# A change to a kernel

A Trainium2 kernel in raw Bass. Each change is traced through the code before it is run; then its result is given, and at the end why.

## The inputs

From the reference program:

~~~python
D_MODEL = 1024
BATCH = 1
SEQ = 512
DEPTH = 2
N_A = DEPTH // 2
N_B = DEPTH - N_A
HG_DK = 128
HG_HEADS = D_MODEL // HG_DK
HG_DV = D_MODEL // HG_HEADS
HG_WIDTH = HG_HEADS * HG_DK
HG_VWIDTH = HG_HEADS * HG_DV
HG_CHUNK = 64
ATT_HD = 64
ATT_QH = D_MODEL // ATT_HD
ATT_KVH = 4
ATT_G = ATT_QH // ATT_KVH
WINDOW = 128
FFN_HIDDEN = -(-8 * D_MODEL // (3 * 256)) * 256
PLE_DIM = 256
DEEPNORM_ALPHA = (2.0 * DEPTH) ** 0.25
DEEPNORM_BETA = (8.0 * DEPTH) ** -0.25
LN_EPS = 1e-5
RMS_EPS = 1e-6
kernel_name = 'yoco_hgrn2_swa_sink_alibi_deepnorm'
_drawn_inputs = setup_inputs
def setup_inputs(seed: int = 0) -> dict:
    key = jax.random.key(seed)
    ks = jax.random.split(key, 24)
    D = D_MODEL
    nrm = lambda k, shape, scale: jax.random.normal(k, shape, jnp.float32) * scale
    kvd = ATT_KVH * ATT_HD
    qd = ATT_QH * ATT_HD
    return {
        'x': nrm(ks[0], (BATCH, SEQ, D), 1.0),
        'p': nrm(ks[1], (DEPTH, BATCH, SEQ, PLE_DIM), 1.0),
        'a_w_in': jnp.concatenate([
            nrm(ks[2], (N_A, D, 2 * HG_WIDTH), D ** -0.5),
            nrm(ks[3], (N_A, D, HG_VWIDTH), D ** -0.5 * DEEPNORM_BETA),
            nrm(ks[4], (N_A, D, HG_VWIDTH), D ** -0.5)], axis=-1),
        'a_lower_bound': nrm(ks[5], (N_A + 1, HG_WIDTH), 0.5),
        'a_norm_gain': 1.0 + nrm(ks[6], (N_A, HG_DV), 0.05),
        'a_w_out': nrm(ks[7], (N_A, HG_VWIDTH, D), HG_VWIDTH ** -0.5 * DEEPNORM_BETA),
        'kv_w': jnp.concatenate([
            nrm(ks[8], (D, kvd), D ** -0.5),
            nrm(ks[9], (D, kvd), D ** -0.5 * DEEPNORM_BETA)], axis=-1),
        'kv_b': nrm(ks[10], (2 * kvd,), 0.02),
        'b_w_q': nrm(ks[11], (N_B, D, qd), D ** -0.5),
        'b_b_q': nrm(ks[12], (N_B, qd), 0.02),
        'b_sinks': nrm(ks[13], (N_B, ATT_QH), 1.0),
        'b_w_out': nrm(ks[14], (N_B, qd, D), qd ** -0.5 * DEEPNORM_BETA),
        'b_b_out': nrm(ks[15], (N_B, D), 0.02),
        'ffn_w_gate_up': nrm(ks[16], (DEPTH, D, 2 * FFN_HIDDEN), D ** -0.5),
        'ffn_w_down': nrm(ks[17], (DEPTH, FFN_HIDDEN, D), FFN_HIDDEN ** -0.5 * DEEPNORM_BETA),
        'ple_w_up': nrm(ks[18], (DEPTH, PLE_DIM, D), PLE_DIM ** -0.5 * DEEPNORM_BETA),
        'ple_w_gate': nrm(ks[19], (DEPTH, D, D), D ** -0.5),
        'ple_b_gate': nrm(ks[20], (DEPTH, D), 0.02),
        'ln_gain': 1.0 + nrm(ks[21], (DEPTH, 3, D), 0.05),
        'ln_bias': nrm(ks[22], (DEPTH, 3, D), 0.02),
    }
def setup_inputs(seed=0):
    import zlib
    import numpy as np
    out = dict(_drawn_inputs(seed))
    spreads = {}
    factors = {'a_lower_bound': 4.652,
     'a_norm_gain': 5.055,
     'kv_b': 8.0,
     'b_b_q': 64.0,
     'b_sinks': 7.24,
     'b_b_out': 4.05,
     'ple_b_gate': 27.74}
    for name, (base, spread) in spreads.items():
        noise = np.random.default_rng([zlib.crc32(name.encode()), seed]).standard_normal(out[name].shape)
        drawn = base * np.exp(spread * noise) if base else spread * noise
        out[name] = __import__('jax').numpy.asarray(drawn.astype(out[name].dtype))
    for name, factor in factors.items():
        out[name] = (out[name] * factor).astype(out[name].dtype)
    return out
~~~

## The kernel

This version passes the check below. Parts that the changes do not touch are left out, as marked.

~~~python
from contextlib import ExitStack
import concourse.bass as bass
from concourse import mybir
F32 = mybir.dt.float32
F32R = mybir.dt.float32r
BF16 = mybir.dt.bfloat16
U16 = mybir.dt.uint16
ALU = mybir.AluOpType
ACT = mybir.ActivationFunctionType
AX_X = mybir.AxisListType.X
P = 128
def yoco_trunk(nc, x_in, p_in, a_w_in, a_lb, a_gain, a_w_out, kv_w, kv_b, w_q, b_q, sinks, w_o, b_o,
               w_gu, w_dn, w_up, w_gate, b_gate, ln_g, ln_b, out):
    S, D = x_in.shape[1:]
    NT = D // P
# ... lines 16 to 24 left out
    LAYERS = w_gu.shape[0]
    ALPHA = (2.0 * LAYERS) ** 0.25
# ... lines 27 to 32 left out
    HALF = S // 2
# ... lines 34 to 43 left out
    R_GU, R_DN, R_PLE = [], [], []
    for layer in range(LAYERS):
# ... lines 46 to 51 left out
        R_DN.append([])
        for n in PARTS:
            R_GU[layer].append(at)
            R_DN[layer].append(at + n // 2)
# ... lines 56 to 60 left out
    with ExitStack() as ctx:
        def sb(name, shape, dt=F32):
            return ctx.enter_context(nc.sbuf_tensor(name, shape, dt))
        def sem(name):
            return ctx.enter_context(nc.semaphore(name))
        bank = ctx.enter_context(nc.psum_tensor("bank", [P, 8, S], F32))
        x = sb("x", [P, NT, S])
        x_hi = sb("x_hi", [P, NT, S], F32R)
        x_lo = sb("x_lo", [P, NT, S], F32R)
# ... lines 70 to 80 left out
        vec = sb("vec", [P, 160])
# ... lines 82 to 115 left out
        sum_y, sum_sq, mean, mean_sq, var, rstd = (carve(S) for _ in range(6))
        out_rows = arena[:, 0:TT * D].rearrange("p (t d) -> p t d", t=TT)
        C_G, C_B = 0, LAYERS * 3 * NT
        C_KV = 2 * LAYERS * 3 * NT
        C_BQ = C_KV + 2 * KVD // P
        C_BO = C_BQ + NT
        N_A = C_BO + NT
        C_PG = N_A
        C_LB = C_PG + LAYERS * NT
        C_NG = C_LB + 2 * NT
        N_ALL = C_NG + 1
        w_landed = [sem(f"w_landed{s}") for s in range(4)]
        up_landed = [sem(f"up_landed{s}") for s in range(4)]
        w_hi_ready, w_lo_ready = sem("w_hi_ready"), sem("w_lo_ready")
        unit_done = sem("unit_done")
        bank_free = [sem("bank_free0"), sem("bank_free1")]
        rows_landed = [sem("rows_landed0"), sem("rows_landed1")]
        vecs_landed, sink_landed = sem("vecs_landed"), sem("sink_landed")
        p_landed = [sem("p_landed0"), sem("p_landed1")]
        consts, masks, far_ready = sem("consts"), sem("masks"), sem("far_ready")
        turned, turn_read = sem("turned"), sem("turn_read")
# ... lines 137 to 142 stand in the diff
        kd0_r, kd_r, qd_r, tot_r = (sem(n) for n in ("kdec_begun", "kdec_ready", "qdec_ready", "totals"))
        pe_vtr, vrow_r, pe_diag, pe_lvl, a_r = (sem(n) for n in
                                                ("v_turned", "v_rows", "diag_done", "level_done", "a_ready"))
        pe_kt, kt_r, pe_ds, st_r, pe_o = (sem(n) for n in
                                          ("k_turned", "k_rows", "state_terms", "states", "o_done"))
        osq_r, orow_r, pe_ms, rms_r, oinv_r, on_r, og_r, oh_r = (
            sem(n) for n in ("o_squared", "o_copied", "o_mean_sq", "o_rms_r", "o_inv_r", "o_normed", "o_gated", "o_hi"))
        silu_r = [sem(f"silu{i}") for i in range(LAYERS)]
        hhi_r = [sem(f"hidden_hi{i}") for i in range(LAYERS)]
        gate_r = sem("ple_gate")
        biased = sem("ao_biased")
        y_r, sq_done, sumy_r, sumsq_r = (sem(n) for n in ("y_ready", "y_squared", "sum_y_r", "sum_sq_r"))
        stat_mm, mean_r, msq_r, var_r, std_r, rstd_r = (
            sem(n) for n in ("stat_mm", "mean_r", "mean_sq_r", "var_r", "std_r", "rstd_r"))
        cen_r, nrm_r = sem("centred"), sem("normed")
        half_done = sem("half_done")
        q_ok = sem("query_tile")
        up_r = sem("ple_last_product")
        k_w, k_ok, v_w, v_turn, v_ok = (sem(n) for n in ("k_biased", "k_both", "v_biased", "v_turned_b", "v_ok"))
        s_done, sc_r, mx_r, nmx_r, exp_r, den_r, rden_r, p_r = (
            sem(n) for n in ("scores_done", "scores_r", "max_r", "neg_max_r", "exp_r", "den_r", "rden_r", "p_r"))
        t_done, pta_r, ptb_r, pv_done, ohi_r = (sem(n) for n in ("p_turned", "pt_a", "pt_b", "pv_done", "att_hi"))
        fin_t, fin_c, stored = sem("out_turned"), sem("out_copied"), sem("stored")
# ... lines 166 to 168 left out
        def x_before(n):
            return NT + 2 * NT * n
        def bank_of(hf, u):
            return u if hf == 0 else 2 + u
        def half(hf):
            return slice(hf * HALF, (hf + 1) * HALF)
        def f32(ap):
            return ap.bitcast(F32)
# ... lines 177 to 184 left out
        def _(sp):
# ... lines 186 to 193 left out
            def square(r, w):
                for i in range(2):
                    for s in range(4):
                        load(r + i, s // 2, s % 2, tile_of(w, (4 * i + s) * P, 0, NT), NT)
# ... lines 198 to 213 left out
            square(R_WO, a_w_out[0])
            for layer in range(LAYERS):
                if layer == 1:
                    for s in range(4):
                        load(R_KV, s // 2, s % 2, tile_of(kv_w, s * P, 0, NT), NT)
                    square(R_Q, w_q[0])
                    square(R_AO, w_o[0])
# ... lines 221 to 224 left out
                for part, n in enumerate(PARTS):
                    with sp.Fori(0, n // 2) as i:
                        for s in range(4):
                            col = (s % 2) * F + (j0 + s // 2) * P
                            load(R_GU[layer][part] + i, s // 2, s % 2,
                                 tile_of(w_gu[layer], i * (2 * P) + col, 0, NT), NT)
                    for i in range(2):
                        for s in range(4):
                            load(R_DN[layer][part] + i, s // 2, s % 2,
# ... lines 234 to 247 left out
        def _(pool):
# ... lines 249 to 269 left out
            def head(h):
                pool.wait_ge(k_r, h + 1)
                if not isinstance(h, int):
                    pool.wait_ge(pe_kt, h)
                    pool.wait_ge(st_r, 3 * h)
                for l in range(LEVELS):
                    if l == 0:
                        pool.wait_ge(f_r, h + 1)
                    else:
                        pool.wait_ge(tot_r, LEVELS * h + l)
                    pair = tot[l].rearrange("p (b two) -> p b two", two=2)
                    pool.tensor_tensor(tot[l + 1], pair[:, :, 0], pair[:, :, 1], ALU.mult).then_inc(tot_r, 1)
                    if l == 0:
                        pool.tensor_copy(k_dec, k_raw).then_inc(kd0_r, 1)
            head(0)
            with pool.Fori(1, HEADS) as h:
                head(h)
            def centre(n):
                for hf in range(2):
                    pool.wait_ge(mean_r, 2 * n + hf + 1)
# ... lines 290 to 297 stand in the diff
                    d = dist.rearrange("p (b s) -> p b s", b=TT)
                    pool.iota(dist, pattern=[[0, TT], [-1, 2 * WIN]], base=WIN, channel_multiplier=1,
                              allow_small_or_imprecise_dtypes=True).then_inc(far_ready, 1)
                    pool.wait_ge(far_ready, 2)
                    pool.affine_select(out=dist, in_=dist, compare_op=ALU.is_ge, fill=FAR, base=WIN,
                                       pattern=[[0, TT], [-1, 2 * WIN]], channel_multiplier=1
                                       ).then_inc(far_ready, 1)
                    pool.wait_ge(far_ready, 3)
                    pool.affine_select(out=dist, in_=dist, compare_op=ALU.is_ge, fill=FAR, base=-1,
                                       pattern=[[0, TT], [1, 2 * WIN]], channel_multiplier=-1
                                       ).then_inc(far_ready, 1)
                    pool.wait_ge(far_ready, 4)
                    pool.memset(d[:, 0, 0:WIN], FAR).then_inc(far_ready, 1)
        @block.scalar
        def _(act):
            def split_unit_hi(r, s, kt):
                act.wait_ge(w_landed[s], 16 * (r + 1))
                act.activation(w_hi[:, s, 0:kt * P], w_raw[:, s, 0:kt * P], ACT.Copy).then_inc(w_hi_ready, 1)
            def split_hi(r, par, kt):
                for u in range(2):
# ... lines 318 to 324 left out
                    act.activation(w_hi[:, s, 0:kt * P], w_raw[:, s, 0:kt * P], ACT.Copy).then_inc(w_hi_ready, 1)
            act.dma_start(vec_rows[0:C_B, 0, :], ln_g.rearrange("l c (t p) -> (l c t) p", p=P)
                         ).then_inc(vecs_landed, 16)
            act.dma_start(vec_rows[C_B:C_KV, 0, :], ln_b.rearrange("l c (t p) -> (l c t) p", p=P)
# ... lines 329 to 339 left out
            for k in range(NT):
                act.wait_ge(turned, k + 1)
                act.activation(x[:, k, :], bank[:, 4 + k % 4, :], ACT.Copy).then_inc(x_f32, 1)
                act.activation(x_hi[:, k, :], bank[:, 4 + k % 4, :], ACT.Copy).then_inc(x_hi_ready, 1)
# ... lines 344 to 347 left out
            def embedding_hi(layer):
                for k in range(PT):
                    act.wait_ge(turned, 1 + NT + PT * layer + k + 1)
                    act.activation(pe_hi[:, k, :], bank[:, 4 + k, :], ACT.Copy).then_inc(p_hi_ready, 1)
            def project(i):
# ... lines 353 to 355 left out
                act.activation(s_n, bank[:, 1, :], ACT.Sigmoid, scale=-1.0).then_inc(sn_r, 1)
            def project_vg(i):
                act.wait_ge(unit_done, 4 * i + 4)
                act.activation(v_t, bank[:, 2, :], ACT.Copy).then_inc(vt_r, 1)
                act.activation(s_g, bank[:, 3, :], ACT.Sigmoid).then_inc(sg_r, 1)
            def keys(h):
                act.wait_ge(pe_kt, h + 1)
                act.activation(kd_row[:, :, :], bank[:, 6, 0:3 * P].rearrange("p (c k) -> p c k", c=3), ACT.Copy
                               ).then_inc(kt_r, 1)
            def readout(h):
                act.wait_ge(pe_o, h + 1)
                act.activation(o_sq, bank[:, 6, :], ACT.Square).then_inc(osq_r, 1)
                act.activation(o_row, bank[:, 6, :], ACT.Copy).then_inc(orow_r, 1)
                act.wait_ge(pe_ms, h + 1)
                act.activation(o_rms, bank[:, 7, :], ACT.Sqrt, bias=eps_rms).then_inc(rms_r, 1)
            def mixed(h):
                act.wait_ge(og_r, h + 1)
                act.activation(mid_hi[:, bass.ds(h, 1), :].rearrange("p a s -> p (a s)"), o_g, ACT.Copy
                               ).then_inc(oh_r, 1)
            eps_rms = vec[:, N_ALL:N_ALL + 1]
# ... lines 376 to 397 left out
            mixed(HEADS - 2)
            keys(HEADS - 1)
            readout(HEADS - 1)
            mixed(HEADS - 1)
            def squares(n, i, par):
                for u in range(2):
                    j = 4 * i + 2 * par + u
                    act.wait_ge(y_r, 10 * n + j + 1)
                    if j >= 2:
                        act.wait_ge(sumsq_r, 7 * n + max(1, j - 2))
                    act.activation(sq[u], x[:, j, :], ACT.Square).then_inc(sq_done, 1)
            def norm(n, r, next_kt, take=None):
                def square(hf, u):
                    if take is not None:
                        take(hf, u)
                    at_ = half(hf)
                    act.wait_ge(y_r, 10 * n + 5 + 2 * hf + u)
# ... lines 415 to 450 stand in the diff
                        split_hi(r0 + i, 1, kt)
                    take(i, 0)
                    split_hi(r0 + i + 1, 0, kt if i < n - 1 else next_kt)
                    take(i, 1)
            def last_rounds(r, kt, next_kt, take):
                take(0, 0)
                split_hi(r + 1, 0, kt)
                take(0, 1)
                split_hi(r + 1, 1, kt)
                take(1, 0)
                if next_kt is not None:
                    split_hi(r + 2, 0, next_kt)
            def hidden(layer, part, i, par):
                r = R_GU[layer][part] + i
                n = sum(PARTS[:part]) + 2 * i + par
                act.wait_ge(unit_done, 4 * r + 2 * par + 2)
                act.activation(act_t[par], bank[:, 2 * par, :], ACT.Silu).then_inc(silu_r[layer], 1)
                act.wait_ge(bank_free[par], freed(r + 1))
                act.activation(mid_hi[:, bass.ds(2 * i + par, 1), :].rearrange("p a s -> p (a s)"), hid[par],
                               ACT.Copy).then_inc(hhi_r[layer], 1)
            def last_pair(to, hf, u, r, n, func, bias):
# ... lines 472 to 475 left out
                return act.activation(to[:, half(hf)], bank[:, bank_of(hf, u), 0:HALF], func, bias=bias)
            def gate(layer, i, par):
# ... lines 478 to 480 left out
                for u in range(2):
# ... lines 482 to 484 left out
                    act.activation(act_t[u], bank[:, 2 * par + u, :], ACT.Sigmoid, bias=vec[:, c:c + 1]
# ... lines 486 to 488 left out
            for layer in range(LAYERS):
                if layer == 1:
                    act.wait_ge(unit_done, 4 * R_KV + 2)
                    act.wait_ge(far_ready, 1)
                    for u in range(2):
                        for side in range(2):
                            at_ = slice(HD * side, HD * side + HD)
                            ins = act.activation(k_pad[at_, 2 * u + side, WIN:], bank[at_, u, :], ACT.Identity,
                                                 bias=vec[at_, C_KV + u:C_KV + u + 1])
# ... lines 498 to 500 left out
                    for u in range(2):
                        act.activation(v_cols[:, u, :], bank[:, 2 + u, :], ACT.Identity,
                                       bias=vec[:, C_KV + 2 + u:C_KV + 3 + u]
                                       ).then_inc(bank_free[1] if u else v_w, 1)
                    split_hi(R_Q, 1, NT)
                    for n in range(QH + 4):
                        if n >= 5 and n % 2:
                            t = (n - 5) // 2
                            act.wait_ge(pv_done, 2 * t + 2)
                            act.activation(mid_hi[:, t, :], bank[:, 6, :], ACT.Copy).then_inc(ohi_r, 1)
                        if 3 <= n < QH + 3:
# ... lines 512 to 515 left out
                            act.activation(turned_to, bank[:, 4, :], ACT.Copy).then_inc(pta_r, 1)
                        if n < QH:
                            b, at_ = n % 2, scores[n % 3]
                            act.wait_ge(nmx_r, n + 1)
                            act.activation(stat[:, b, 3, :], stat[:, b, 1, :], ACT.Exp, bias=sink[:, n:n + 1])
                            for blk in range(TT):
                                ins = act.activation(at_[:, blk, :], at_[:, blk, :], ACT.Exp,
                                                     bias=stat[:, b, 1, blk:blk + 1],
                                                     accum_out=stat[:, b, 2, blk:blk + 1])
                            ins.then_inc(exp_r, 1)
                        if 1 <= n <= QH:
# ... lines 527 to 529 left out
                            for blk in range(TT):
                                ins = act.activation(at_[:, blk, :], at_[:, blk, :], ACT.Copy,
                                                     scale=stat[:, c, 4, blk:blk + 1])
# ... lines 533 to 537 left out
                    def bias_out(i, par):
                        for u in range(2):
# ... lines 540 to 543 left out
                            act.activation(act_t[u], bank[:, 2 * par + u if j else 7, :], ACT.Identity,
                                           bias=vec[:, C_BO + j:C_BO + j + 1]).then_inc(biased, 1)
                    def bias_last(hf, u):
# ... lines 547 to 549 left out
                        last_pair(act_t[u % 2], hf, u, R_AO + 1, 3, ACT.Identity, vec[:, c:c + 1]
# ... lines 551 to 562 left out
                for part, n in enumerate(PARTS):
                    r = R_GU[layer][part]
                    def gate_up(i, next_kt):
                        hidden(layer, part, i, 0)
                        split_hi(r + i + 1, 0, next_kt)
                        hidden(layer, part, i, 1)
                        split_hi(r + i + 1, 1, next_kt)
                    if part:
# ... lines 571 to 574 left out
                    if part < len(PARTS) - 1:
                        rounds(R_DN[layer][part], 2, n, NT, lambda i, par: None)
                r = R_DN[layer][-1] + 1
# ... lines 578 to 582 left out
                def gate_last(hf, u):
# ... lines 584 to 586 left out
                    last_pair(act_t[u % 2], hf, u, R_PLE[layer] + 1, 3 * layer + 2, ACT.Sigmoid, vec[:, c:c + 1]
# ... lines 588 to 592 left out
        def _(dve):
            def split_unit_lo(r, s, kt):
                dve.wait_ge(w_hi_ready, 4 * r + s + 1)
                dve.tensor_tensor(w_lo[:, s, 0:kt * P], w_raw[:, s, 0:kt * P], f32(w_hi[:, s, 0:kt * P]),
                                  ALU.subtract).then_inc(w_lo_ready, 1)
# ... lines 598 to 600 left out
            dve.memset(vec[:, N_ALL:N_ALL + 1], 1e-6)
            for k in range(NT):
                dve.wait_ge(x_f32, k + 1)
                dve.wait_ge(x_hi_ready, k + 1)
                dve.tensor_tensor(x_lo[:, k, :], x[:, k, :], f32(x_hi[:, k, :]), ALU.subtract).then_inc(x_ready, 1)
# ... lines 606 to 608 left out
            dve.tensor_copy(vec[:, 0:N_A], bank[:, 4, 0:N_A])
            dve.tensor_copy(vec[:, N_A:N_ALL], bank[:, 4, P:P + N_ALL - N_A]).then_inc(turn_read, 1)
            dve.wait_ge(turn_read, 1)
            dve.tensor_tensor(lbs[:, 2, :], vec[:, C_LB:C_LB + NT], vec[:, C_LB + NT:C_LB + 2 * NT], ALU.subtract
                              ).then_inc(lb_ready, 1)
            dve.wait_ge(lb_ready, 2)
            dve.tensor_scalar(lbs[:, 1, :], lbs[:, 0, :], -1.0, 1.0, ALU.mult, ALU.add).then_inc(lb_ready, 1)
            def embedding_lo(layer):
                for k in range(PT):
                    dve.wait_ge(p_hi_ready, PT * layer + k + 1)
                    dve.tensor_tensor(pe_lo[:, k, :], bank[:, 4 + k, :], f32(pe_hi[:, k, :]), ALU.subtract
                                      ).then_inc(p_lo_ready, 1)
            dve.memset(a_mat, 0.0).then_inc(a_r, 1)
            def project(i):
                dve.wait_ge(sq_r, i + 1)
                dve.scalar_tensor_tensor(q_t, bank[:, 0, :], QSCALE, s_q, ALU.mult, ALU.mult).then_inc(q_r, 1)
                dve.wait_ge(sf_r, i + 1)
                dve.tensor_scalar(f_t, s_f, lbs[:, 1, bass.ds(i, 1)], lbs[:, 0, bass.ds(i, 1)], ALU.mult, ALU.add
                                  ).then_inc(f_r, 1)
                dve.wait_ge(sn_r, i + 1)
                dve.tensor_scalar(k_raw, s_n, lbs[:, 1, bass.ds(i, 1)], None, ALU.mult).then_inc(k_r, 1)
            def gate_of(i):
                dve.wait_ge(sg_r, i + 1)
                dve.tensor_tensor(g_t, bank[:, 3, :], s_g, ALU.mult).then_inc(g_r, 1)
            def query(i):
                dve.wait_ge(q_r, i + 1)
                dve.wait_ge(f_r, i + 1)
                dve.tensor_tensor(q_dec, q_t, f_t, ALU.mult).then_inc(qd_r, 1)
            def scores_of(h, read_before):
# ... lines 638 to 641 left out
                for l in range(LEVELS):
# ... lines 643 to 648 left out
                    dve.tensor_tensor(second(q_dec, l), second(q_dec, l), totals(l, 0), ALU.mult).then_inc(qd_r, 1)
                    dve.tensor_tensor(first(k_dec, l), first(k_dec, l), totals(l, 1), ALU.mult).then_inc(kd_r, 1)
# ... lines 651 to 657 left out
            def states(h):
# ... lines 659 to 662 left out
                for c in (1, 2):
                    dve.wait_ge(st_r, 3 * h + c)
                    dve.scalar_tensor_tensor(state[:, c, :], state[:, c - 1, :], tot[LEVELS][:, c:c + 1],
                                             term[:, c, :], ALU.mult, ALU.add).then_inc(st_r, 1)
            def gated(h):
                dve.wait_ge(orow_r, h + 1)
                dve.wait_ge(g_r, h + 1)
                dve.scalar_tensor_tensor(o_n, o_row, vec[:, C_NG:C_NG + 1], g_t, ALU.mult, ALU.mult
                                         ).then_inc(on_r, 1)
            def readout(h, piece):
# ... lines 673 to 677 left out
                elif piece == 5:
                    dve.wait_ge(oinv_r, 4 * h + 4)
                    dve.wait_ge(on_r, h + 1)
                    dve.tensor_tensor(o_g, o_n, o_inv, ALU.mult).then_inc(og_r, 1)
                elif piece == 6:
                    dve.wait_ge(oh_r, h + 1)
                    at_ = bass.ds(h, 1)
                    dve.tensor_tensor(mid_lo[:, at_, :].rearrange("p a s -> p (a s)"), o_g,
                                      f32(mid_hi[:, at_, :]).rearrange("p a s -> p (a s)"), ALU.subtract
# ... lines 687 to 716 left out
            def sums(n, i, par):
                pp = 2 * i + par
                dve.wait_ge(y_r, 10 * n + 2 * pp + 2)
                if pp == 0:
                    dve.tensor_tensor(sum_y, x[:, 0, :], x[:, 1, :], ALU.add).then_inc(sumy_r, 1)
                    dve.wait_ge(sq_done, 10 * n + 2)
                    dve.tensor_tensor(sum_sq, sq[0], sq[1], ALU.add).then_inc(sumsq_r, 1)
                else:
                    for j in (2 * pp, 2 * pp + 1):
                        dve.wait_ge(sumy_r, 7 * n + j - 1)
                        dve.tensor_tensor(sum_y, sum_y, x[:, j, :], ALU.add).then_inc(sumy_r, 1)
                    for j in (2 * pp, 2 * pp + 1):
                        dve.wait_ge(sq_done, 10 * n + j + 1)
                        dve.wait_ge(sumsq_r, 7 * n + j - 1)
                        dve.tensor_tensor(sum_sq, sum_sq, sq[j % 2], ALU.add).then_inc(sumsq_r, 1)
            def sums_half(n, hf):
                at_ = half(hf)
                dve.wait_ge(y_r, 10 * n + 7 + 2 * hf)
                dve.wait_ge(sumy_r, 7 * n + 5 + hf)
                dve.tensor_tensor(sum_y[:, at_], sum_y[:, at_], x[:, NT - 2, at_], ALU.add).then_inc(sumy_r, 1)
                dve.wait_ge(sq_done, 10 * n + 7 + 2 * hf)
                dve.wait_ge(sumsq_r, 7 * n + 5 + hf)
                dve.tensor_tensor(sum_sq[:, at_], sum_sq[:, at_], sq[0][:, at_], ALU.add).then_inc(sumsq_r, 1)
# ... lines 740 to 749 stand in the diff
                    dve.wait_ge(var_r, 4 * n + 2 * hf + 1)
                    dve.tensor_scalar(var[:, at_], var[:, at_], 0.0, 1e-5, ALU.max, ALU.add).then_inc(var_r, 1)
                def invert(hf):
                    dve.wait_ge(std_r, 2 * n + hf + 1)
                    dve.reciprocal(rstd[:, half(hf)], rstd[:, half(hf)]).then_inc(rstd_r, 1)
# ... lines 755 to 772 stand in the diff
                take(1, 3)
                free_bank(1)
# ... lines 775 to 782 stand in the diff
                low(0, NT - 1)
                for k in range(1, NT):
                    scale(1, k)
                    low(1, k - 1)
                    if k == 4 and next_kt is not None:
                        split_lo(r + 1, 1, next_kt)
                low(1, NT - 1)
            def rounds(r0, n, kt, next_kt, take):
                for i in range(n):
                    if i:
                        split_lo(r0 + i, 1, kt)
                    take(i, 0)
                    split_lo(r0 + i + 1, 0, kt if i < n - 1 else next_kt)
                    take(i, 1)
            def last_rounds(r, kt, next_kt, take):
                take(0, 0)
                split_lo(r + 1, 0, kt)
                take(0, 1)
                split_lo(r + 1, 1, kt)
# ... lines 802 to 813 stand in the diff
                            ins.then_inc(y_r, 1)
                    if not final:
                        ins.then_inc(bank_free[par], 1)
                    else:
                        sums(n, i, par)
                        free_bank(par)
                return take
            def add_half(n, r, scale):
                def take(hf, u):
                    if hf == 0:
                        dve.wait_ge(half_done, 2 * n + u - 1)
                    else:
                        dve.wait_ge(unit_done, 4 * r + u + 1)
                    at_ = x[:, NT // 2 + u, half(hf)]
                    dve.scalar_tensor_tensor(at_, at_, scale, bank[:, bank_of(hf, u), 0:HALF],
                                             ALU.mult, ALU.add).then_inc(y_r, 1)
                return take
            def hidden(layer, part, i, par):
                r = R_GU[layer][part] + i
                n = sum(PARTS[:part]) + 2 * i + par
                dve.wait_ge(silu_r[layer], n + 1)
                dve.tensor_tensor(hid[par], bank[:, 2 * par + 1, :], act_t[par], ALU.mult
# ... lines 836 to 838 left out
                dve.tensor_tensor(mid_lo[:, at_, :].rearrange("p a s -> p (a s)"), hid[par],
                                  f32(mid_hi[:, at_, :]).rearrange("p a s -> p (a s)"), ALU.subtract
                                  ).then_inc(mid_ready, 1)
            last_rounds(R_WO, NT, NT, add_to_stream(0, R_WO, ALPHA, True))
            norm(0, R_WO + 1, NT, add_half(0, R_WO + 1, ALPHA))
            for layer in range(LAYERS):
                if layer == 1:
# ... lines 846 to 854 left out
                    def query_tile(j):
                        dve.wait_ge(unit_done, 4 * R_Q + j + 1)
                        dve.tensor_scalar(q_s[j % 2], bank[:, 7, :], vec[:, C_BQ + j:C_BQ + j + 1], ASCALE,
                                          ALU.add, ALU.mult).then_inc(q_ok, 1)
# ... lines 859 to 867 left out
                    for n in range(QH + 4):
# ... lines 869 to 875 left out
                        if n < QH:
# ... lines 877 to 880 left out
                            dve.scalar_tensor_tensor(scores[n % 3].rearrange("p b s -> p (b s)"), dist, -slope,
                                                     bank[:, 2 * b:2 * b + 2, :].rearrange("p a s -> p (a s)"),
                                                     ALU.mult, ALU.add).then_inc(sc_r, 1)
# ... lines 884 to 886 left out
                            dve.tensor_scalar(stat[:, b, 1, :], stat[:, b, 0, :], sink[:, n:n + 1], -1.0,
                                              ALU.max, ALU.mult).then_inc(nmx_r, 1)
                        if 1 <= n <= QH:
                            m, c = n - 1, (n - 1) % 2
                            dve.wait_ge(exp_r, m + 1)
                            dve.tensor_tensor(stat[:, c, 3, :], stat[:, c, 3, :], stat[:, c, 2, :], ALU.add
                                              ).then_inc(den_r, 1)
                            dve.wait_ge(den_r, m + 1)
                            dve.reciprocal(stat[:, c, 4, :], stat[:, c, 3, :]).then_inc(rden_r, 1)
                        if n - 1 in SPLIT_AT:
                            split_unit_lo(R_Q + SPLIT_AT[n - 1] // 4, SPLIT_AT[n - 1] % 4, NT)
                        if n >= 5 and n % 2:
                            t = (n - 5) // 2
                            dve.wait_ge(ohi_r, t + 1)
                            dve.tensor_tensor(mid_lo[:, t, :], bank[:, 6, :], f32(mid_hi[:, t, :]),
                                              ALU.subtract).then_inc(mid_ready, 1)
                        if n % 2 and (n + 3) // 2 < NT:
                            query_tile((n + 3) // 2)
                    def project_out(i, par):
# ... lines 906 to 917 stand in the diff
                    split_lo(R_AO + 1, 0, NT)
                    project_out(0, 0)
                    project_out(0, 1)
                    split_lo(R_AO + 1, 1, NT)
                    embedding_lo(1)
                    project_out(1, 0)
                    split_lo(R_AO + 2, 0, NT)
                    norm(3, R_AO + 1, NT, project_last)
                for part, n in enumerate(PARTS):
                    r = R_GU[layer][part]
                    def gate_up(i, next_kt):
                        hidden(layer, part, i, 0)
                        split_lo(r + i + 1, 0, next_kt)
                        hidden(layer, part, i, 1)
                        split_lo(r + i + 1, 1, next_kt)
                    if part:
                        split_lo(r, 1, NT)
                    with dve.Fori(0, n // 2 - 1) as i:
                        gate_up(i, NT)
# ... lines 937 to 943 stand in the diff
                def embed(i, par):
                    for u in range(2):
                        dve.wait_ge(gate_r, 10 * layer + 4 * i + 2 * par + u + 1)
                        ins = dve.tensor_tensor(hid[u], bank[:, 4 + u, :], act_t[u], ALU.mult)
                    ins.then_inc(bank_free[par], 1)
# ... lines 949 to 954 stand in the diff
                def embed_last(hf, u):
                    at_ = half(hf)
                    dve.wait_ge(gate_r, 10 * layer + 5 + 2 * hf + u)
# ... lines 958 to 963 stand in the diff
                last_rounds(R_PLE[layer], KMAX, next_kt, embed)
                norm(3 * layer + 2, R_PLE[layer] + 1, next_kt, embed_last)
            for n, (t, side) in enumerate(RESULT):
                dve.wait_ge(fin_t, n // 2 + 1)
                dve.tensor_copy(out_rows[:, t, side * S:(side + 1) * S], bank[:, 2 * t + side, :]
                                ).then_inc(fin_c, 1)
        @block.tensor
        def _(pe):
            def product(to, s, k, hi, lo, start, stop):
                cols = slice(k * P, (k + 1) * P)
                pe.matmul(to, w_hi[:, s, cols], hi, start=start, stop=False)
                pe.matmul(to, w_hi[:, s, cols], lo, start=False, stop=False)
                return pe.matmul(to, w_lo[:, s, cols], hi, start=False, stop=stop)
            def free(r, par, taken=None):
                if isinstance(taken, tuple):
                    pe.wait_ge(*taken)
                elif taken is not None:
# ... lines 981 to 983 left out
            def pair(r, par, kt, hi, lo, ready, base, also=None, taken=None, ks=None):
                for k in range(kt) if ks is None else ks:
                    if k == 0:
                        free(r, par, taken)
                    if ready is not None:
# ... lines 989 to 996 left out
                    if also is not None:
                        also(k)
            def opening(r, n, up=None):
                free(r, 0)
                for hf in range(2):
                    for k in range(NT):
                        pe.wait_ge(x_ready, x_before(n) + NT * hf + k + 1)
                        for s in range(2):
                            if k == 0 and hf == 0:
                                pe.wait_ge(w_lo_ready, 4 * r + s + 1)
                            ins = product(bank[:, s, half(hf)], s, k, x_hi[:, k, half(hf)], x_lo[:, k, half(hf)],
                                          k == 0, k == NT - 1)
                            if up is None and hf and k == NT - 1:
# ... lines 1010 to 1014 left out
            def statistics(n, hf):
                at_, to = half(hf), bank[:, 6 + hf, :]
                pe.wait_ge(sumy_r, 7 * n + 6 + hf)
                pe.matmul(to[:, 0:HALF], ones_d[:, :], sum_y[:, at_], start=True, stop=False)
                pe.wait_ge(y_r, 10 * n + 8 + 2 * hf)
                pe.matmul(to[:, 0:HALF], ones_d[:, :], x[:, NT - 1, at_], start=False, stop=True)
                pe.wait_ge(sumsq_r, 7 * n + 6 + hf)
                pe.matmul(to[:, HALF:S], ones_d[:, :], sum_sq[:, at_], start=True, stop=False)
                pe.wait_ge(sq_done, 10 * n + 8 + 2 * hf)
                pe.matmul(to[:, HALF:S], ones_d[:, :], sq[1][:, at_], start=False, stop=True
                          ).then_inc(stat_mm, 1)
            def closing(r, kt, hi, lo, n, up=False):
                free(r, 1)
                for hf in range(2):
                    if hf:
                        pe.wait_ge(bank_free[0], freed(r + 1))
                    for u in (2, 3):
                        pe.wait_ge(w_lo_ready, 4 * r + u + 1)
                        to = bank[:, bank_of(hf, u), :]
                        for k in range(kt):
                            ins = product(to[:, 0:HALF], u, k, hi[:, k, half(hf)], lo[:, k, half(hf)],
# ... lines 1036 to 1038 left out
                        if up:
                            ins = up_product(to[:, HALF:S], u, half(hf))
# ... lines 1041 to 1053 left out
            pair(0, 0, NT, x_hi, x_lo, x_ready, 0, ks=range(4))
# ... lines 1055 to 1121 left out
            pair(0, 0, NT, x_hi, x_lo, x_ready, 0, ks=range(4, NT))
            pair(0, 1, NT, x_hi, x_lo, x_ready, 0)
# ... lines 1124 to 1127 left out
            with pe.Fori(1, HEADS) as i:
                h = i - 1
                pair(i, 0, NT, x_hi, x_lo, None, 0, lambda k: recur(h, k), k_r)
                pair(i, 1, NT, x_hi, x_lo, None, 0, lambda k: recur(h, NT + k), g_r)
# ... lines 1132 to 1140 left out
            def rounds(r0, n, kt, hi, lo, ready, base):
                if n:
                    with pe.Fori(r0, r0 + n) as r:
# ... lines 1144 to 1147 left out
            for layer in range(LAYERS):
                if layer == 1:
                    opening(R_KV, 2)
                    pair(R_KV, 1, NT, x_hi, x_lo, None, 0)
                    def query_tile(j, ks):
                        for k in ks:
# ... lines 1154 to 1157 left out
                            ins = product(bank[:, 7, :], j % 4, k, x_hi[:, k, :], x_lo[:, k, :],
# ... lines 1159 to 1243 left out
                for part, n in enumerate(PARTS):
                    r = R_GU[layer][part]
                    if part == 0:
                        opening(r, 3 * layer)
                        pair(r, 1, NT, x_hi, x_lo, None, 0)
                    rounds(r + (part == 0), n // 2 - (part == 0), NT, x_hi, x_lo, None, 0)
                    r, base = R_DN[layer][part], M_GU[layer][part]
                    if part < len(PARTS) - 1:
# ... lines 1252 to 1255 left out
                        closing(r + 1, n, mid_hi, mid_lo, 3 * layer + 1)
                n = 3 * layer + 2
                for pp in range(NT // 2 - 1):
                    r, par = R_PLE[layer] + pp // 2, pp % 2
                    if pp == 0:
                        opening(r, n - 1, up=True)
                        pe.wait_ge(p_lo_ready, PT * (layer + 1))
                    else:
                        free(r, par)
                        for k in range(NT):
                            for s in (2 * par, 2 * par + 1):
                                if k == 0:
                                    pe.wait_ge(w_lo_ready, 4 * r + s + 1)
                                product(bank[:, s, :], s, k, x_hi[:, k, :], x_lo[:, k, :], k == 0, k == NT - 1)
                        pe.wait_ge(bank_free[1 - par], freed(r + par))
                    for u in range(2):
                        up_product(bank[:, 4 + u, :], 2 * par + u, slice(0, S)).then_inc(unit_done, 1)
# ... lines 1273 to 1279 stand in the diff
                    if k % 4 == 3:
                        ins.then_inc(fin_t, 1)
_INS = ['x', 'p', 'a_w_in', 'a_lower_bound', 'a_norm_gain', 'a_w_out', 'kv_w', 'kv_b', 'b_w_q', 'b_b_q', 'b_sinks',
        'b_w_out', 'b_b_out', 'ffn_w_gate_up', 'ffn_w_down', 'ple_w_up', 'ple_w_gate', 'ple_b_gate', 'ln_gain',
        'ln_bias']
def kernel(**inputs):
    import numpy as _np
    import concourse.bacc as _bacc
    from concourse import mybir as _mybir
    from concourse.bass_utils import run_bass_kernel_spmd as _run
    nc = _bacc.Bacc("TRN2", target_bir_lowering=False, num_devices=1)
    arrays, args = {}, []
    for name in _INS:
        a = _np.ascontiguousarray(inputs[name])
        arrays[f"in_{name}_dram"] = a
        args.append(nc.dram_tensor(f"in_{name}_dram", a.shape, _mybir.dt.from_np(a.dtype), kind="ExternalInput").ap())
    shape = inputs['x'].shape
# ... lines 1297 to 1300 left out
~~~

## The check

Each version is built for the chip and then run in the instruction-level simulator with its race detector on. The run must end, and the outputs must be finite and agree with the reference within bounds. A version can fail by a data race, a semaphore race, a deadlock, NaN or inf, wrong values, a read of memory that it has not written, or a refusal by the build. The simulator fills memory that was never written with NaN and refuses most reads of bytes that still belong to an earlier tile.

## Change 1, to the kernel above

~~~diff
--- before.py
+++ after.py
@@ -137,6 +137,7 @@
         lb_ready = sem("lb_ready")
         p_hi_ready, p_lo_ready = sem("p_hi_ready"), sem("p_lo_ready")
         x_f32, x_hi_ready, x_ready = sem("x_f32"), sem("x_hi_ready"), sem("x_ready")
+        x_kept = sem("x_kept")
         mid_ready = sem("mid_ready")
         sq_r, sf_r, sn_r, sg_r, vt_r = (sem(n) for n in ("sig_q", "sig_f", "sig_n", "sig_g", "v_copied"))
         q_r, f_r, k_r, g_r = (sem(n) for n in ("q_ready", "forget_ready", "k_ready", "gate_ready"))
@@ -290,8 +291,16 @@
                     for k in range(NT):
                         pool.tensor_tensor(x[:, k, half(hf)], x[:, k, half(hf)], mean[:, half(hf)], ALU.subtract
                                            ).then_inc(cen_r, 1)
+            def keep(n):
+                for k in range(NT):
+                    c = C_B + NT * n + k
+                    pool.wait_ge(x_ready, x_before(n) + NT + k + 1)
+                    pool.tensor_scalar(x[:, k, :], x[:, k, :], vec[:, c:c + 1], None, ALU.add
+                                       ).then_inc(x_kept, 1)
             for n in range(3 * LAYERS):
                 centre(n)
+                if n < 3 * LAYERS - 1:
+                    keep(n)
                 if n == 0:
                     pool.wait_ge(x_ready, x_before(1))
                     pool.memset(k_pad[:, :, 0:WIN], 0.0).then_inc(far_ready, 1)
@@ -415,36 +424,38 @@
                     if hf == 0:
                         act.wait_ge(sumsq_r, 7 * n + 2 + u)
                     act.activation(sq[u % 2][:, at_], x[:, NT // 2 + u, at_], ACT.Square).then_inc(sq_done, 1)
-                def deviation(hf):
+                def mean_squared(hf):
                     act.wait_ge(mean_r, 2 * n + hf + 1)
                     act.activation(mean_sq[:, half(hf)], mean[:, half(hf)], ACT.Square).then_inc(msq_r, 1)
+                def deviation(hf):
                     act.wait_ge(var_r, 4 * n + 2 * hf + 2)
                     act.activation(rstd[:, half(hf)], var[:, half(hf)], ACT.Sqrt).then_inc(std_r, 1)
                 def apply(hf, ks):
                     for k in ks:
-                        c = NT * n + k
-                        done = x_before(n) + NT * hf + k + 1
+                        at_, c = half(hf), C_B + NT * n + k
                         act.wait_ge(nrm_r, 2 * NT * n + NT * hf + k + 1)
-                        act.activation(x[:, k, half(hf)], x[:, k, half(hf)], ACT.Identity,
-                                       scale=vec[:, C_G + c:C_G + c + 1], bias=vec[:, C_B + c:C_B + c + 1]
-                                       ).then_inc(x_f32, 1)
                         if n < 3 * LAYERS - 1:
-                            act.wait_ge(x_f32, done)
-                            act.activation(x_hi[:, k, half(hf)], x[:, k, half(hf)], ACT.Copy
+                            act.activation(x_hi[:, k, at_], x[:, k, at_], ACT.Identity, bias=vec[:, c:c + 1]
                                            ).then_inc(x_hi_ready, 1)
+                        else:
+                            act.activation(x[:, k, at_], x[:, k, at_], ACT.Identity, bias=vec[:, c:c + 1]
+                                           ).then_inc(x_f32, 1)
                 square(0, 2)
                 square(0, 3)
                 act.activation(vec[0:1, N_ALL + 1 + n:N_ALL + 2 + n], eps_rms[0:1, :], ACT.Sqrt)
+                mean_squared(0)
                 deviation(0)
                 square(1, 2)
                 square(1, 3)
-                apply(0, range(4))
+                apply(0, range(3))
+                mean_squared(1)
+                apply(0, range(3, 5))
                 deviation(1)
-                apply(0, range(4, NT))
-                apply(1, range(4))
+                apply(0, range(5, NT))
+                apply(1, range(3))
                 if next_kt is not None:
                     split_hi(r + 1, 1, next_kt)
-                apply(1, range(4, NT))
+                apply(1, range(3, NT))
             def rounds(r0, n, kt, next_kt, take):
                 for i in range(n):
                     if i:
@@ -740,10 +751,11 @@
             def free_bank(par):
                 dve.engine_nop().then_inc(bank_free[par], 1)
             def norm(n, r, next_kt, take):
-                def moments(hf):
+                def means(hf):
+                    dve.wait_ge(stat_mm, 2 * n + hf + 1)
+                    dve.tensor_copy(mean[:, half(hf)], bank[:, 6 + hf, 0:HALF]).then_inc(mean_r, 1)
+                def variance(hf):
                     at_ = half(hf)
-                    dve.wait_ge(stat_mm, 2 * n + hf + 1)
-                    dve.tensor_copy(mean[:, at_], bank[:, 6 + hf, 0:HALF]).then_inc(mean_r, 1)
                     dve.wait_ge(msq_r, 2 * n + hf + 1)
                     dve.tensor_tensor(var[:, at_], bank[:, 6 + hf, HALF:S], mean_sq[:, at_], ALU.subtract
                                       ).then_inc(var_r, 1)
@@ -755,18 +767,22 @@
                     dve.wait_ge(rstd_r, 2 * n + hf + 1)
                 def low(hf, k):
                     if n < 3 * LAYERS - 1:
+                        c = C_B + NT * n + k
                         dve.wait_ge(x_hi_ready, x_before(n) + NT * hf + k + 1)
-                        dve.tensor_tensor(x_lo[:, k, half(hf)], x[:, k, half(hf)], f32(x_hi[:, k, half(hf)]),
-                                          ALU.subtract).then_inc(x_ready, 1)
+                        dve.scalar_tensor_tensor(x_lo[:, k, half(hf)], x[:, k, half(hf)], vec[:, c:c + 1],
+                                                 f32(x_hi[:, k, half(hf)]), ALU.add, ALU.subtract
+                                                 ).then_inc(x_ready, 1)
                 def scale(hf, k):
+                    c = C_G + NT * n + k
                     dve.wait_ge(cen_r, 2 * NT * n + NT * hf + k + 1)
-                    dve.tensor_tensor(x[:, k, half(hf)], x[:, k, half(hf)], rstd[:, half(hf)], ALU.mult
-                                      ).then_inc(nrm_r, 1)
+                    dve.scalar_tensor_tensor(x[:, k, half(hf)], x[:, k, half(hf)], vec[:, c:c + 1],
+                                             rstd[:, half(hf)], ALU.mult, ALU.mult).then_inc(nrm_r, 1)
                 take(0, 2)
                 sums_half(n, 0)
                 take(0, 3)
-                moments(0)
+                means(0)
                 take(1, 2)
+                variance(0)
                 sums_half(n, 1)
                 invert(0)
                 scale(0, 0)
@@ -775,8 +791,10 @@
                 for k in range(1, NT):
                     scale(0, k)
                     low(0, k - 1)
+                    if k == 2:
+                        means(1)
                     if k == 4:
-                        moments(1)
+                        variance(1)
                     if k == 6:
                         invert(1)
                 scale(1, 0)
@@ -802,12 +820,14 @@
                 take(1, 0)
                 if next_kt is not None:
                     split_lo(r + 2, 0, next_kt)
-            def add_to_stream(n, r0, scale, final):
+            def add_to_stream(n, r0, scale, final, kept=None):
                 def take(i, par):
                     r = r0 + i
                     for u in range(2):
                         j = 4 * i + 2 * par + u
                         dve.wait_ge(unit_done, 4 * r + 2 * par + u + 1)
+                        if kept is not None:
+                            dve.wait_ge(x_kept, kept + j + 1)
                         ins = dve.scalar_tensor_tensor(x[:, j, :], x[:, j, :], scale, bank[:, 2 * par + u, :],
                                                        ALU.mult, ALU.add)
                         if final:
@@ -906,12 +926,14 @@
                         for u in range(2):
                             j = 4 * i + 2 * par + u
                             dve.wait_ge(biased, j + 1)
+                            dve.wait_ge(x_kept, NT * 2 + j + 1)
                             dve.scalar_tensor_tensor(x[:, j, :], x[:, j, :], ALPHA, act_t[u], ALU.mult, ALU.add
                                                      ).then_inc(y_r, 1)
                         free_bank(par)
                         sums(3, i, par)
                     def project_last(hf, u):
                         dve.wait_ge(biased, 5 + 2 * hf + u)
+                        dve.wait_ge(x_kept, NT * 2 + NT // 2 + u + 1)
                         at_ = x[:, NT // 2 + u, half(hf)]
                         dve.scalar_tensor_tensor(at_, at_, ALPHA, act_t[u % 2][:, half(hf)], ALU.mult, ALU.add
                                                  ).then_inc(y_r, 1)
@@ -937,7 +959,8 @@
                     gate_up(n // 2 - 1, n)
                     if part < len(PARTS) - 1:
                         rounds(R_DN[layer][part], 2, n, NT,
-                               add_to_stream(3 * layer + 1, R_DN[layer][part], ALPHA if part == 0 else 1.0, False))
+                               add_to_stream(3 * layer + 1, R_DN[layer][part], ALPHA if part == 0 else 1.0, False,
+                                             NT * 3 * layer if part == 0 else None))
                 r = R_DN[layer][-1] + 1
                 last_rounds(r - 1, PARTS[-1], KMAX, add_to_stream(3 * layer + 1, r - 1, 1.0, True))
                 norm(3 * layer + 1, r, KMAX, add_half(3 * layer + 1, r, 1.0))
@@ -949,6 +972,7 @@
                     dve.wait_ge(bank_free[par], freed(R_PLE[layer] + i + 1))
                     for u in range(2):
                         j = 4 * i + 2 * par + u
+                        dve.wait_ge(x_kept, NT * (3 * layer + 1) + j + 1)
                         dve.scalar_tensor_tensor(x[:, j, :], x[:, j, :], ALPHA, hid[u], ALU.mult, ALU.add
                                                  ).then_inc(y_r, 1)
                     sums(3 * layer + 2, i, par)
@@ -958,6 +982,7 @@
                     dve.tensor_tensor(hid[u % 2][:, at_], bank[:, bank_of(hf, u), HALF:S], act_t[u % 2][:, at_],
                                       ALU.mult).then_inc(up_r, 1)
                     dve.wait_ge(up_r, 4 * layer + 2 * hf + u - 1)
+                    dve.wait_ge(x_kept, NT * (3 * layer + 1) + NT // 2 + u + 1)
                     y = x[:, NT // 2 + u, at_]
                     dve.scalar_tensor_tensor(y, y, ALPHA, hid[u % 2][:, at_], ALU.mult, ALU.add).then_inc(y_r, 1)
                 next_kt = NT if layer == 0 else None
@@ -1273,7 +1298,7 @@
                 closing(R_PLE[layer] + 1, NT, x_hi, x_lo, n, up=True)
             for hf in range(2):
                 for k in range(NT):
-                    pe.wait_ge(x_f32, x_before(3 * LAYERS - 1) + NT * hf + k + 1)
+                    pe.wait_ge(x_f32, NT + NT * hf + k + 1)
                     for t in (2 * hf, 2 * hf + 1):
                         ins = pe.transpose(bank[:, 2 * t + k // 4, (k % 4) * P:(k % 4 + 1) * P],
                                            x[:, k, t * P:(t + 1) * P], ident[:, :])
~~~

### Trace

1. The hunks, in order.
- A new semaphore `x_kept`.
- Pool gets `keep(n)`, which adds the bias column `C_B + NT*n + k` into `x[:, k, :]` after `centre(n)`, for n = 0 to 4.
- Scalar `norm`: `deviation` is split into `mean_squared` and `deviation`. `apply` writes `x_hi` directly with a bias. Only the last norm writes x and raises `x_f32`. The `apply` ranges move.
- Vector `norm`: `moments` is split into `means` and `variance`.
- `low` adds the bias before subtracting `x_hi`, and `scale` folds in the gain.
- `variance(0)` now stands after `take(1, 2)`. `means(1)` goes at k == 2 and `variance(1)` at k == 4.
- `add_to_stream` gets `kept`. The attention projection, the FFN's part 0 and the embedding adds wait on `x_kept`.
- The tensor engine's final `x_f32` wait becomes `NT + NT * hf + k + 1`.

2. Can `keep` overwrite x too early? With NT = 8, `x_before(n)` is 8 + 16n. For n = 0, `keep` waits for 17 at k = 0, 20 at k = 3 and 24 at k = 7. Vector issues `low(0, 0..7)` (counts 9 to 16), then `low(1, 0..7)` (17 to 24). Each `low(1, k)` waits on `x_hi_ready` from the Scalar read of the same x slice. Both halves of tile k have therefore been read by Scalar and Vector when Pool writes. The wait closes it.

3. Does any add read x without its bias? `x_kept` rises 8 per norm.
- FFN part 0 uses `NT * 3 * layer`: 0 for layer 0 after `keep(0)`, 24 for layer 1 after `keep(3)`. With j = 0, 3, 7 the waits are base + 1, + 4, + 8.
- The attention projection uses 16 + j + 1 after `keep(2)`.
- The embedding uses 8(3·layer + 1) + j + 1: first 9 for layer 0 and 33 for layer 1. `embed_last` uses NT//2 + u + 1, which gives j = 6 and 7.
- Later FFN parts follow part 0, which updated all eight tiles.
- `norm(0)` adds to the input x, which carries no pending bias. These indices match.

4. Are the new operands legal and written? `vec[:, 0:N_A]` holds gain columns 0 to 47 and bias columns 48 to 95, and `dve.wait_ge(turn_read, 1)` follows its copies. Pool reaches `vec` only after Vector's much later `x_ready`. Pool touches SBUF alone in `keep`. `scalar_tensor_tensor` with a `[P, 1]` pointer and two SBUF streams starts every operand on partition 0, so the Vector quadrant hazard in the Trainium skill's "VectorE: DVE Perf Modes" page does not arise. In arithmetic, x·rstd·gain, then + bias − x_hi, equals the old low part.

5. Does the final `x_f32` count fit? The input phase raises it 8 times. Norms 0 to 4 no longer raise it, and norm 5 raises it 16 times. The waits run from 9 to 24, so the last is met by the last increment.

6. Does the new Scalar/Vector order of `norm` progress when `take` is `add_half` (n = 0, 1 and 4)? Vector `take(1, 2)` waits on `unit_done` only, so it is met without anything that Scalar issues behind `deviation(0)`. Vector then runs `variance(0)`, and Scalar `deviation(0)` gets its `var_r` of 4n + 2. Scalar goes on to `square(1, 2)`, which meets Vector's `sums_half(n, 1)`. Norms 0 and 1 go through.
   In the second half, `means(1)` after `scale(0, 2)` and `low(0, 1)` needs `statistics(n, 1)`. That needs `y_r` and `sq_done` from `take(1, 3)` and `square(1, 3)`, both earlier. Scalar's `mean_squared(1)` follows `apply(0, 0..2)`, whose last `nrm_r` comes from `scale(0, 2)`. `variance(1)` at k == 4 comes after `low(0, 3)`, which needs Scalar's `apply(0, 3)`. That follows `mean_squared(1)`, which needs only `means(1)`. Scalar's `deviation(1)` after `apply(0, 4)` needs `scale(0, 4)` and `variance(1)`; both are reached. No cycle there.

7. Is it the same when `take` needs Scalar, as in layer 0's embedding (n = 2)? Vector runs `norm(3 * layer + 2, ..., embed_last)`, and `embed_last(hf, u)` begins with `dve.wait_ge(gate_r, 10 * layer + 5 + 2 * hf + u)`. For (0, 2) that is 7, for (0, 3) it is 8, for (1, 2) it is 9 and for (1, 3) it is 10. The rounds before supply 6: (0, par 0), (0, par 1) and (1, par 0), two each. Scalar's `last_rounds` stops at `take(1, 0)`, so the last four come from `gate_last(hf, u)`, which the Scalar norm calls through `take(hf, u)` inside `square(hf, u)`. The call site handing it over and its increment are in left-out lines, but the counts and the `take` parameter match this use.

8. Scalar order at n = 2: `square(0, 2)` gives gate 7; `square(0, 3)` gives gate 8; then the Sqrt, `mean_squared(0)`, `deviation(0)`, and only afterwards `square(1, 2)`, which gives gate 9. `deviation(0)` begins with `act.wait_ge(var_r, 4 * n + 2 * hf + 2)`, which is 10.
   Vector order: `take(0, 2)`, `sums_half(2, 0)`, `take(0, 3)`, `means(0)`, `take(1, 2)`, `variance(0)`. Norms 0 and 1 leave `var_r` at 8, and `variance(0)` supplies 9 and 10.
   Vector stands in `take(1, 2)` for gate 9. Scalar stands before `square(1, 2)` for `var_r` 10. Each needs an instruction behind the other's wait. Before the change `moments(0)`, with both increments, stood before `take(1, 2)`, and the cycle did not exist.

9. Could anything else raise either semaphore? `var_r` is raised only by the two printed Vector instructions of the moment code. Gate 9 belongs to half 1, unit 2, in Scalar's queue. The Trainium skill's PSUM page states that the Scalar and Vector queues are strict FIFO, so neither waiting engine passes its stalled instruction. The attention norm (n = 3) has the same shape: `project_last(1, 2)` waits `biased` 9 from `bias_last`, behind the same `deviation(0)`.

10. Weighing: the bias deferral, its counts and the final `x_f32` wait hold. Norms 0 and 1 should run clean. At norm 2 Scalar and Vector wait on each other on every schedule, and Pool and the tensor engine then starve. The forecast is a deadlock at layer 0's embedding norm.

Verdict before the run: it deadlocks (chance of passing: 3 in 100).

### Result

The version deadlocked.

~~~text
DeadlockException: Deadlock detected!
simulate(): machine quiescent with 46 timeline(s) still parked — deadlock:
  core 0 I-1596: parked on SemWait { wait: SyncWait { sync_type: semaphore, id: 176, ant_name: Some("var_r"), wait_mode: sem_ge_imm, wait_value: Some(10), wait_reg: None }, receive_overhead_ns: 8 }
  core 0 I-327: parked on SemWait { wait: SyncWait { sync_type: semaphore, id: 109, ant_name: Some("w_lo_ready"), wait_mode: sem_ge_imm, wait_value: Some(119), wait_reg: None }, receive_overhead_ns: 0 }
  core 0 I-3696: parked on SemWait { wait: SyncWait { sync_type: semaphore, id: 167, ant_name: Some("ple_gate"), wait_mode: sem_ge_imm, wait_value: Some(9), wait_reg: None }, receive_overhead_ns: 7 }
[cut]
~~~

## Trying a fix

Step 8 of the trace found this fault. The printed lines match: I-1596 is parked on `var_r` at 10, the wait in `deviation(0)`, and I-3696 on `ple_gate` at 9, the wait in `embed_last(1, 2)`. `w_lo_ready` 119 is likely starved by it; the rest is cut.

~~~diff
--- before.py
+++ after.py
@@ -445,6 +445,6 @@
                 act.activation(vec[0:1, N_ALL + 1 + n:N_ALL + 2 + n], eps_rms[0:1, :], ACT.Sqrt)
                 mean_squared(0)
+                square(1, 2)
                 deviation(0)
-                square(1, 2)
                 square(1, 3)
                 apply(0, range(3))
~~~

Scalar now raises gate 9 (or `biased` 9) before waiting for `var_r`, so Vector passes `take(1, 2)` and reaches `variance(0)`. `square(1, 2)` needs only `y_r` from that take and whatever `take` itself awaits; `square(1, 3)` stays behind `deviation(0)`, matching Vector's `invert(0)` before `take(1, 3)`. Vector keeps its new order. The risk is a left-out wait in `gate_last` or `bias_last`, or a race over the deferred bias that the deadlock hid; both look small. Chance of passing: 87 in 100.

The patched version passed the check.

The pass confirms that the exchanged order frees the queues; the patched version was not run on a chip. The patch cures the fault and keeps Vector's new order. It gives up the place of Scalar's half-0 `Sqrt` ahead of `square(1, 2)`. That `Sqrt` already had to follow `take(1, 2)` on Vector from change 1 on, since `deviation(0)` waits for `variance(0)`. Norms 3 and 5 share this `norm`, so no other place needs mending. The forecast's remark on waits in `gate_last` and `bias_last` was a guess at left-out lines.

## Why change 1 failed

The rule: where two in-order queues feed each other, an engine has to issue the increment that its partner awaits before it waits for anything behind that partner's wait. It comes from the printed waits and the Trainium skill's PSUM page, which calls the Scalar and Vector queues strict FIFO. Before the change, `moments(0)` stood ahead of `take(1, 2)` and protected these lines. A chip would hang too on the failing order; not run.

The trace in hindsight. The forecast was right, and step 8 decided it. Step 7 rested partly on left-out lines, the hand-over of `gate_last` and its increment; the parked `ple_gate` wait supports it. Step 9's second site, norm 3, was not reached by the failing version. The patched version ran through it, since the same Scalar `norm` serves it. The passing result bears out the `x_kept` counts and the `x_f32` renumbering of steps 2, 3 and 5 for the simulator.

To carry over. When a producer block on one in-order engine is moved past a callback, check every callback passed in: if one waits on a second engine, confirm that the second engine issues that increment before it waits on the moved block.
